# A change to a kernel

A Trainium2 kernel in raw Bass. Each change is traced through the code before it is run; then its result is given, and at the end why.

## The inputs

From the reference program:

~~~python
D_MODEL = 1024
BATCH = 1
SEQ = 256
DEPTH = 2
MEM_LEN = 256
GRID_W = 64
CHUNK = 128
Q_BLOCK = 128
EPS = 1e-6
GM_GROUPS = 4
GM_GROUP_DIM = 128
GM_WIDTH = GM_GROUPS * GM_GROUP_DIM
HEAD_DIM = 64
N_Q_HEADS = 8
N_KV_HEADS = 2
Q_PER_KV = N_Q_HEADS // N_KV_HEADS
ATT_WIDTH = N_Q_HEADS * HEAD_DIM
KV_WIDTH = N_KV_HEADS * HEAD_DIM
ROPE_THETA = 10000.0
MIX_WIDTH = GM_WIDTH + ATT_WIDTH
IN_WIDTH = 2 * GM_WIDTH + ATT_WIDTH + 2 * KV_WIDTH
SPLITS = (GM_WIDTH, 2 * GM_WIDTH, 2 * GM_WIDTH + ATT_WIDTH, 2 * GM_WIDTH + ATT_WIDTH + KV_WIDTH)
X_HEADS = 4
X_HEAD_DIM = D_MODEL // X_HEADS
N_EXPERTS = 16
EC_FACTOR = 2
EXPERT_FF = 1024
RWKV_HEADS = 8
RWKV_HEAD_DIM = 64
RWKV_DIM = RWKV_HEADS * RWKV_HEAD_DIM
DECAY_LORA = 64
ICLR_LORA = 64
GATE_LORA = 128
LNX_EPS = 64e-5
MLA_HEADS = 8
QK_NOPE_DIM = 64
QK_ROPE_DIM = 32
V_HEAD_DIM = 64
Q_LORA_RANK = 256
KV_LORA_RANK = 128
NEG_INF = -1e30
FFN_DIM = 2816
CONV_WIDTH = 3
NORM_EPS = 1e-6
MAX_POS_OFFSET = 1024
def setup_inputs(seed=0):
    out = dict(first_inputs(seed))
    for name, value in second_inputs(seed + 1).items():
        if name != "x":
            out[name + "_2"] = value
    return out
def setup_inputs(seed=0):
    import zlib
    import numpy as np
    out = dict(_drawn_inputs(seed))
    spreads = {}
    factors = {'xattn_norm_g': 4.088,
     'attn_norm_2': 2.767,
     'iclr_base_2': 2.971,
     'lnx_w_2': 6.483,
     'lnx_b_2': 6.608,
     'q_norm_2': 8.0,
     'kv_norm_2': 7.12,
     'conv_b_2': 3.676,
     'final_norm_2': 7.883,
     'ffn_norm_2': 2.969}
    for name, (base, spread) in spreads.items():
        noise = np.random.default_rng([zlib.crc32(name.encode()), seed]).standard_normal(out[name].shape)
        drawn = base * np.exp(spread * noise) if base else spread * noise
        out[name] = jnp.asarray(drawn.astype(out[name].dtype))
    for name, factor in factors.items():
        out[name] = (out[name] * factor).astype(out[name].dtype)
    return out
~~~

## The kernel

This version passes the check below. Parts that the changes do not touch are left out, as marked.

~~~python
import math
import numpy as np
import concourse.bass as bass
from concourse import mybir
from concourse.alu_op_type import AluOpType as ALU
F32 = mybir.dt.float32
I32 = mybir.dt.int32
U32 = mybir.dt.uint32
ACT = mybir.ActivationFunctionType
AX = mybir.AxisListType
P = 128
D = 1024
KD = D // P
T = 256
NT = T // P
L = 2
EPS = 1e-6
BANK = 512
GM_W, GM_G = 512, 4
NQ, NKV, HD = 8, 2, 64
HEADS_QK = NQ + NKV
XH, XD = 4, 256
E, CAP, FF = 16, 32, 1024
RW = 512
PAIRS = RW // P
CH = 32
NCH = T // CH
CT = P // CH
# ... lines 29 to 33 left out
FFN = 2816
NF = FFN // P
NUP = NF // 2
LNX_EPS = 64e-5
SLOTS = 6
SLAB = 4096
# ... lines 40 to 63 stand in the diff
    for name, width in (("ident", P), ("head_sum", P), ("ones", P), ("cos1", NT * HD // 2), ("sin1", NT * HD // 2),
                        ("iota_row", T), ("iota_col", NT), ("expert_diag", E), ("causal", 2 * P),
                        ("low16", P), ("up16", P), ("low32x", P), ("up32", P), ("up32d", P),
                        ("scan", T), ("freq", PE_D // 2), ("eps", 64), ("neg_half", 1), ("kk_eps", 1),
# ... lines 68 to 75 left out
        at, width = CONST_COLS[name]
# ... lines 77 to 107 left out
    cols, at = {}, 0
# ... lines 109 to 144 left out
def group(name, pre=(), first=(), mid=(), second=(), post=()):
    GROUPS[name] = (pre, first, mid, second, post)
# ... lines 147 to 156 left out
group("norm_xn", pre=[("m_xn", 2)], first=[("h1_xn", 2), ("v_norm", 2), ("br_xn", 4), ("h2_xn", 2), ("h3_xn", 2)],
      second=[("n1_xn", 2), ("l_norm", 4), ("n2_xn", 2)])
group("norm_T", pre=[("m_T", 4)], first=[("h1_T", 4), ("br_T", 4), ("h2_T", 4), ("h3_T", 4)],
      second=[("n1_T", 4), ("l_T", 2), ("n2_T", 4)])
group("norm_cols_a", pre=[("m_cols_a", 4)], first=[("h1_cols_a", 4), ("br_cols_a", 4), ("h2_cols_a", 4), ("h3_cols_a", 4)],
      second=[("n1_cols_a", 4), ("l_cols", 3), ("n2_cols_a", 4)])
group("norm_cols_d", pre=[("m_cols_d", 4)], first=[("h1_cols_d", 4), ("br_cols_d", 4), ("h2_cols_d", 4), ("h3_cols_d", 4)],
      second=[("n1_cols_d", 4), ("n2_cols_d", 4)])
# ... lines 165 to 187 left out
    group(n, first=[(n, E)])
group("dn_full", first=[("dn_full", 2 * E)])
group("rope_dve", mid=[("rope_ang", 1)])
group("rope_act", mid=[("rope_set", 2)])
group("rw_pe", second=[("rw_full", 7), ("lat_full", 2), ("lora_full", 4), ("kk_full", 2)])
group("rw_act", second=[("rw_scaled", 14), ("lora_in", 1), ("lora_sig", 8), ("kk_root", 2), ("decays", 3)])
group("rw_dve", second=[("mu_set", 1), ("rw_cols", 14), ("lat_rows", 2), ("kk_sq", 1), ("log_w", 1), ("log_c", 4), ("c_less", 1)])
# ... lines 195 to 208 stand in the diff
group("ffn_act", second=[("up_act", NUP)])
class Signals:
    def __init__(self, nc, ctx):
        self.of = {}
# ... lines 213 to 224 left out
    def at(self, signal, l, k=None):
        sem, base, per, at, n = self.of[signal]
        k = n if k is None else k
        return sem, l * per + (base + at) + k
    def prev(self, signal, l):
        sem, base, per, at, n = self.of[signal]
# ... lines 231 to 235 left out
def allocate(nc, ctx):
    m = Memory(nc)
    def sb(name, *shape, dt=F32):
        return ctx.enter_context(nc.sbuf_tensor(name, [P, *shape], dt))
    m.ring = sb("ring", SLOTS, SLAB)
    m.x = sb("x", NT, D)
    m.xn = sb("xn", NT, D)
    m.hT = sb("hT", KD, T)
# ... lines 244 to 251 left out
    m.ps = ctx.enter_context(nc.psum_tensor("ps", [P, 8, BANK], F32))
    m.landed = [ctx.enter_context(nc.semaphore(f"slab_landed{s}")) for s in range(SLOTS)]
    m.free = [ctx.enter_context(nc.semaphore(f"slab_free{s}")) for s in range(SLOTS)]
    m.s = Signals(nc, ctx)
    m.at, m.prev = m.s.at, m.s.prev
    def const(name):
        at, width = CONST_COLS[name]
        return m.con[:, at:at + width]
    m.const = const
    m.ident = const("ident")
    def par(cols, name):
        at, width = cols[name]
# ... lines 264 to 266 left out
    used = [0]
    def view(*shape, at=None):
        n = int(np.prod(shape))
        if at is not None:
            used[0] = at
        a = m.area[:, used[0]:used[0] + n]
        used[0] += n
        assert used[0] <= AREA, used[0]
        if len(shape) == 1:
            return a
        names = "abcd"[:len(shape)]
        return a.rearrange(f"p ({' '.join(names)}) -> p {' '.join(names)}", **dict(zip(names[1:], shape[1:])))
# ... lines 279 to 286 left out
    m.merged = view(NT, 2 * GM_W)
# ... lines 288 to 292 left out
    m.gates, m.slots = view(CAP), view(CAP)
# ... lines 294 to 299 left out
    m.R, m.K, m.V = view(PAIRS, T, at=0), view(PAIRS, T), view(PAIRS, T)
    m.wa, m.gg = view(T), view(T)
    m.lat = view(NT, LAT)
    after_lat = used[0]
# ... lines 304 to 307 left out
    m.arp, m.btp, m.ktp, m.vtp = view(NT, 2, P), view(NT, P), view(NT, P), view(NT, P)
    m.rb = flat[:, 0:512].rearrange("p (a t b) -> p a t b", a=2, t=NT)
    m.WU = flat[:, 512:1024].rearrange("p (t w h b) -> p t w h b", t=NT, w=2, h=2)
    m.H = flat[:, 1024:2048].rearrange("p (n b) -> p n b", b=P)
    m.btok, m.kvtok = view(NT, P), view(2, NT, P)
    m.mat = {n: view(2, NT, P) for n in ("D", "DT", "D2", "D2T", "ID", "X", "Arb", "Aak", "Ark")}
    m.G, m.S = view(NCH, P), view(NCH - 2, P)
    m.QT = m.mat["Aak"][:, 0]
    m.yaT = m.V
    m.latT = view(3, T, at=after_lat)
    m.qm, m.km, m.vm = view(NT, MH + 1, QKD), view(NT, MH, QKD), view(NT, RW)
    m.pm = view(MH, T)
    m.qmT, m.kmT = view(MH, T), view(MH, T)
# ... lines 321 to 329 stand in the diff
    m.fin = view(D, at=12288)
    return m
def slab(m, slot, k, n):
    return m.ring[:, slot, 0:k * n].rearrange("p (k n) -> p k n", n=n)
def act_squares(m, act, src, junk, sums, scale, done):
    for s, j, c in zip(src, junk, sums):
# ... lines 336 to 340 left out
def pe_columns(m, src, full):
    for b in range(4):
        for k in range(2):
            for t in range(NT):
                ins = m.nc.tensor.transpose(m.ps[:, b, k * T + t * P:k * T + (t + 1) * P],
                                            src[:, t, (2 * b + k) * P:(2 * b + k + 1) * P], m.ident)
        ins.then_inc(full, 1)
# ... lines 348 to 359 left out
def dve_scale_rows(m, dst, src, rstd, done):
    for t in range(NT):
        m.nc.vector.tensor_scalar(dst[:, t, :], src[:, t, :], rstd[:, t:t + 1], None, ALU.mult).then_inc(done, 1)
def pe_rows(m, pe, out, lhs, w, ks, k0, start, stop):
    ins = None
# ... lines 365 to 370 left out
    ins = None
    for i, k in enumerate(ks):
        ins = m.nc.tensor.matmul(out, w[:, k, c:c + P], rhs[:, k, :], start=i == 0, stop=i == len(ks) - 1)
# ... lines 374 to 390 left out
    at = CONST_COLS["eps"][0] + eps
# ... lines 392 to 435 left out
def tensor_first(m, pe, l):
    nc, ps, at = m.nc, m.ps, m.at
    mm = nc.tensor.matmul
    def weights(i, k=KD, n=BANK):
        landed1(m, pe, l, i)
        return slab(m, PLAN1[i].slot, k, n)
    def used(i):
        return m.free[PLAN1[i].slot]
# ... lines 444 to 448 left out
    def into_residual(first, full):
        for j in range(4):
            w = weights(first + j, 4)
            nh, kh = j // 2, j % 2
# ... lines 453 to 463 left out
    release = []
    def free_released(ins):
        ins.then_inc(used(release.pop()), 1)
# ... lines 467 to 489 left out
    for b in range(3):
        for i in range(2):
            for t in range(NT):
                if b < 2:
                    h = 2 * (2 * b + i)
                    src = m.rot[:, t, h:h + 2, :].rearrange("p a b -> p (a b)")
                else:
                    src = m.kd[:, t, i].rearrange("p a b -> p (a b)")
# ... lines 498 to 585 left out
def tensor_experts(m, pe, l, release, free_released, columns_of):
    nc, ps, at = m.nc, m.ps, m.at
    mm = nc.tensor.matmul
# ... lines 589 to 598 left out
        ins = nc.tensor.transpose(ps[0:E, 6, t * P:(t + 1) * P], m.aff[:, t, :], m.ident)
# ... lines 600 to 603 left out
        ins = nc.tensor.transpose(ps[:, 6, i * E:(i + 1) * E], m.rep[0:E, i].rearrange("p g c -> p (g c)"), m.ident[0:E, 0:E])
# ... lines 605 to 607 left out
    for nh in range(2):
        for t in range(NT):
            mm(ps[:, 4 + 2 * nh + t, :], m.ident, m.x[:, t, nh * BANK:(nh + 1) * BANK], start=True, stop=False,
               skip_group_check=True)
    w = [slab(m, s, KD, BANK) for s in range(SLOTS)]
    with pe.Fori(0, E) as e:
# ... lines 614 to 636 left out
        for nh in range(2):
# ... lines 638 to 646 left out
        for nh in range(2):
            pe.wait_ge(m.s("dn_rows_a" if nh == 0 else "dn_rows_d"), n)
            for t in range(NT):
                ins = mm(ps[:, 4 + 2 * nh + t, :], m.pick[:, t * P:(t + 1) * P], m.dn[:, nh, :], start=False, stop=True,
                         skip_group_check=True)
# ... lines 652 to 658 left out
def two(bank):
    return bank.rearrange("p (a b) -> p a b", b=T)
# ... lines 661 to 663 left out
def scalar_first(m, act, l):
    nc, ps, at, s = m.nc, m.ps, m.at, m.s
    go = nc.scalar.activation
# ... lines 667 to 693 left out
    for t in range(NT):
        act.wait_ge(*at("at_rows", l, t + 1))
        for br in range(2):
            part = slice(br * GM_W, (br + 1) * GM_W)
# ... lines 698 to 734 left out
    at, s = m.at, m.s
# ... lines 736 to 744 left out
def add_into_x(m, dve, full, base, done):
    for i in range(4):
        nh, t = i // 2, i % 2
# ... lines 748 to 761 left out
def vector_mix(m, dve, l):
    v, ps, at, s = m.nc.vector, m.ps, m.at, m.s
# ... lines 764 to 804 left out
        ins = v.tensor_copy(m.kd[:, t], m.rot[:, t, NQ:, :].unsqueeze(2).to_broadcast([P, NKV, 2, HD]))
# ... lines 806 to 808 left out
    for t in range(NT):
        dve.wait_ge(*at("mix_full", l, t + 1))
        for g in range(GM_G):
            part = slice(g * P, (g + 1) * P)
# ... lines 813 to 835 left out
    for t in range(NT):
        for br in range(2):
            part = slice(br * GM_W, (br + 1) * GM_W)
# ... lines 839 to 843 left out
    v, ps, at, s = m.nc.vector, m.ps, m.at, m.s
# ... lines 845 to 867 left out
def vector_route(m, dve, l):
    v, ps, at, s = m.nc.vector, m.ps, m.at, m.s
# ... lines 870 to 890 left out
    slots, gates = m.slots[0:E], m.gates[0:E]
# ... lines 892 to 903 left out
def vector_experts(m, dve, l):
    v, ps, at, s = m.nc.vector, m.ps, m.at, m.s
# ... lines 906 to 918 left out
    for i in range(4):
        nh, t = i // 2, i % 2
        v.tensor_copy(m.x[:, t, nh * BANK:(nh + 1) * BANK], ps[:, 4 + i, :]).then_inc(s("x_routed"), 1)
# ... lines 922 to 931 left out
def sync_second(m, sp, l):
    d = m.d
    after_first = [L * n for n in HELD1_LAYER]
    def free(i):
        g = PLAN2[i]
        ring_wait(m, sp, g.slot, l * HELD2[g.slot] + (after_first[g.slot] + g.held))
    def load(i, dst, src):
        sp.dma_start(dst, src).then_inc(m.landed[PLAN2[i].slot], 16)
# ... lines 940 to 952 left out
    for j in range(4):
        whole(W_GATES + j, "w_in_2", SHIFT_TILES * P + LAT + j * BANK)
    whole(W_ORW, "w_out_rwkv_2", 0, k=4, n=D)
    whole(W_OMLA, "w_out_mla_2", 0, k=4, n=D)
    for j in range(2):
        whole(W_OUT2 + j, "w_out_2", j * BANK)
# ... lines 959 to 968 stand in the diff
    a = KD * (KVL + PE_D)
    b = a + MH * 2 * NOPE
    return (r[:, 0:a].rearrange("p (k n) -> p k n", k=KD), r[:, a:b].unsqueeze(1),
            r[:, b:b + 2 * MH * QKD].rearrange("p (k n) -> p k n", k=2))
def up_slab(m, i):
    return m.ring[:, PLAN2[i].slot].rearrange("p (g k n) -> p g k n", g=2, k=KD)
def tensor_second(m, pe, l):
    nc, ps, at, s = m.nc, m.ps, m.at, m.s
    mm = nc.tensor.matmul
    release = []
    def landed(i):
        g = PLAN2[i]
        pe.wait_ge(m.landed[g.slot], l * LANDED2[g.slot] + (L * LANDED1_LAYER[g.slot] + g.landed))
    def weights(i, k=KD, n=BANK):
        landed(i)
        return slab(m, PLAN2[i].slot, k, n)
    def used(i):
        return m.free[PLAN2[i].slot]
    def free_released(ins):
        if release:
            ins.then_inc(used(release.pop()), 1)
    def tile_products(out, w, c, rhs, ks):
        for i, k in enumerate(ks):
            ins = mm(out, w[:, k, c:c + P], rhs[:, k, :], start=i == 0, stop=i == len(ks) - 1)
            if i == 0:
                free_released(ins)
        return ins
# ... lines 996 to 1014 left out
        for part, w_part, c0 in ((slice(0, QL), w, QL), (slice(QL, LAT), keys, 0)):
# ... lines 1016 to 1025 left out
    for b in range(4):
        rows = slice(64 * (b // 2), 64 * (b // 2) + 64)
        for i in range(2):
            tile = 2 * (b % 2) + i
            ins = mm(half_bank(m, (5, 6, 7, 0)[b], i), up[rows, tile * P:(tile + 1) * P], m.wa[rows, :], start=True, stop=True)
            if i == 0:
                free_released(ins)
        ins.then_inc(s("lora_full"), 1)
# ... lines 1034 to 1068 stand in the diff
        release.append(W_OUT2 + nh)
    norm_columns("n2")
    for j in range(NUP):
        landed(W_UP + j)
        w = up_slab(m, W_UP + j)
        if j >= 4:
            pe.wait_ge(*at("up_act", l, j - 3))
        for part in range(2):
            for c in range(2):
                ins = tile_products(half_bank(m, (2 * j + part) % 8, c), w[:, part], c * P, m.hT, range(KD))
# ... lines 1079 to 1085 stand in the diff
            nh, t = b // 2, b % 2
            for i in range(n):
                k = 4 * j + i
                ins = mm(ps[:, 4 + b, :], m.act[:, k, t * P:(t + 1) * P], w[:, i, nh * BANK:(nh + 1) * BANK],
# ... lines 1090 to 1100 stand in the diff
    nc, ps, s = m.nc, m.ps, m.s
    mm = nc.tensor.matmul
    M = m.mat
    count = pair_counter(m, l, p)
    units = [(h, t) for h in range(2) for t in range(NT)]
    def unit(b, h, t):
        return ps[:, b, (2 * h + t) * P:(2 * h + t + 1) * P]
    def products(b, lhs, rhs):
# ... lines 1109 to 1121 stand in the diff
                if lhs is None:
                    ins = mm(ps[:, b + h, t * P:(t + 1) * P], m.arp[r, t, 0, :], m.btp[r, t, :], start=True, stop=True)
                else:
# ... lines 1125 to 1156 stand in the diff
    pe.wait_ge(*count("u_rows", 1))
    for h, t in units:
# ... lines 1159 to 1164 stand in the diff
                r = slice(c * CH, (c + 1) * CH)
                lhs, rhs = ((m.WU[r, t, 0], m.btok[r, t, :]), (m.btok[r, t, :], m.WU[r, t, 1]),
                            (m.kvtok[r, 0, t, :], m.kvtok[r, 1, t, :]))[part]
                flat = lambda a: a.rearrange("p h b -> p (h b)") if len(a.shape) == 3 else a
# ... lines 1169 to 1199 stand in the diff
    def head_sums(b0, src, signal):
        for b in range(2):
            mm(ps[:, b0 + b, :], head_sum, src[:, 2 * b:2 * b + 2, :], start=True, stop=True).then_inc(s(signal), 1)
    pe.wait_ge(*at("y_cols", l))
    head_sums(0, m.y, "gn_full")
    pe.wait_ge(*at("bonus_in", l))
    head_sums(4, m.A, "bonus_full")
    pe.wait_ge(*at("gateup_in", l))
    up = m.par2("gate_up")
    for b in range(2):
# ... lines 1210 to 1215 stand in the diff
def tensor_mla(m, pe, l, used):
    nc, ps, at, s = m.nc, m.ps, m.at, m.s
    mm = nc.tensor.matmul
    _, kv_up, q_up = lat_slab(m)
    pe.wait_ge(*at("l_norm", l))
    for b, tiles in ((0, (0, 1)), (1, (2,))):
        for i, c in enumerate(tiles):
            for t in range(NT):
                ins = nc.tensor.transpose(ps[:, b, i * T + t * P:i * T + (t + 1) * P], m.lat[:, t, c * P:(c + 1) * P], m.ident)
        ins.then_inc(s("l_T"), 1)
    pe.wait_ge(*at("l_cols", l))
    pe.wait_ge(*at("ya_cols", l))
    for t in range(NT):
        for b, c0, c1 in ((2, 0, BANK), (3, BANK, MH * QKD)):
            for k in range(2):
                ins = mm(ps[:, b + 2 * t, 0:c1 - c0], m.latT[:, k, t * P:(t + 1) * P], q_up[:, k, c0:c1], start=k == 0, stop=k == 1)
            ins.then_inc(s("q2_full"), 1)
    for t in range(NT):
        for i in range(2):
            mm(ps[:, (6, 0)[t] + i, :], m.latT[:, 2, t * P:(t + 1) * P], kv_up[:, 0, i * BANK:(i + 1) * BANK], start=True, stop=True)\
                .then_inc(s("kv2_full"), 1)
    pe.wait_ge(*at("qk2_rot", l))
    pe.wait_ge(*at("kv2_rows", l))
    for b in range(8):
        for i in range(2):
            h = 2 * (b % 4) + i
            for t in range(NT):
                src = (m.qm if b < 4 else m.km)[:, t, h, :]
                ins = nc.tensor.transpose(ps[0:QKD, b, i * T + t * P:i * T + (t + 1) * P], src, m.ident)
                if b == 0 and i == 0 and t == 0:
                    ins.then_inc(used(W_LAT), 1)
        ins.then_inc(s("qk2_T"), 1)
    pe.wait_ge(*at("qk2_cols_a", l))
    pe.wait_ge(*at("qk2_cols_d", l))
# ... lines 1250 to 1287 left out
def scalar_second(m, act, l):
    nc, ps, at, s = m.nc, m.ps, m.at, m.s
    go = nc.scalar.activation
# ... lines 1291 to 1310 left out
    for b in range(2):
        act.wait_ge(*at("kk_full", l, b + 1))
        go(m.rs[:, 2 * b:2 * b + 2, :], two(ps[:, 1 + b, :]), ACT.Sqrt, bias=m.const("kk_eps")).then_inc(s("kk_root"), 1)
    act.wait_ge(*at("c_less", l))
    go(m.LW, m.LW, ACT.Exp).then_inc(s("decays"), 1)
    go(m.E1, m.C, ACT.Exp).then_inc(s("decays"), 1)
    act.wait_ge(*at("decays", l, 2))
    go(m.C, m.C, ACT.Exp, scale=-1.0).then_inc(s("decays"), 1)
    with act.Fori(0, PAIRS) as p:
        scalar_pair(m, act, l, p)
    for b in range(2):
        act.wait_ge(*at("y_mid", l, b + 1))
        go(m.LW[:, 2 * b:2 * b + 2, :], m.y[:, 2 * b:2 * b + 2, :], ACT.Square, scale=HD ** -0.5).then_inc(s("gn_sq"), 1)
    for b in range(2):
        act.wait_ge(*at("var_full", l, b + 1))
        go(m.C[:, 2 * b:2 * b + 2, :], two(ps[:, 2 + b, :]), ACT.Sqrt, bias=m.const("lnx_eps")).then_inc(s("gn_root"), 1)
# ... lines 1327 to 1329 left out
        for i, part in enumerate((slice(0, QL), slice(QL, QL + KVL))):
# ... lines 1331 to 1333 left out
    for c in range(3):
# ... lines 1335 to 1337 left out
        go(m.latT[:, c, :], half_bank(m, c // 2, c % 2), ACT.Copy, scale=gain).then_inc(s("l_cols"), 1)
    for i in range(4):
        act.wait_ge(*at("kv2_full", l, i + 1))
        heads = ps[:, (6, 7, 0, 1)[i], :].rearrange("p (h d) -> p h d", d=2 * NOPE)
        half = slice(4 * (i % 2), 4 * (i % 2) + 4)
        go(m.km[:, i // 2, half, 0:NOPE], heads[:, :, 0:NOPE], ACT.Copy).then_inc(s("kv2_rows"), 1)
        go(m.vm[:, i // 2, (i % 2) * 256:(i % 2 + 1) * 256].rearrange("p (h d) -> p h d", d=NOPE), heads[:, :, NOPE:], ACT.Copy)\
            .then_inc(s("kv2_rows"), 1)
    for b in range(4):
        act.wait_ge(*at("qk2_T", l, b + 1))
        go(m.qmT[0:QKD, 2 * b:2 * b + 2, :], two(ps[0:QKD, b, :]), ACT.Copy).then_inc(s("qk2_cols_a"), 1)
    for t in range(NT):
# ... lines 1350 to 1352 left out
        for h in range(MH):
            go(m.pm[:, h, 0:(t + 1) * P], mla_scores(m, t)[:, h, :], ACT.Exp, bias=col(S_MAX + MH * t + h), scale=QKD ** -0.5,
               accum_out=col(S_SUM + MH * t + h)).then_inc(s("s2_exp"), 1)
        if t:
            act.wait_ge(*at("o2_full", l, 1))
# ... lines 1358 to 1366 stand in the diff
        act.wait_ge(*at("up_full", l, 2 * j + 1))
        if j >= 2:
            act.wait_ge(*at("up_act", l, j - 1))
        for c in range(2):
            f = 2 * j + c
            go(m.cb[:, j % 2, c, :], half_bank(m, 2 * j % 8, c), ACT.Identity, bias=m.par2("conv_b")[:, f:f + 1],
               scale=m.par2("conv_w")[:, 2 * NF + f:2 * NF + f + 1]).then_inc(s("up_base"), 1)
        act.wait_ge(*at("up_conv", l, j + 1))
        go(m.cb[:, j % 2], m.cb[:, j % 2], ACT.Gelu).then_inc(s("up_gelu"), 1)
def mla_prob_columns(m, op, t, j, *args):
    n = (4, 2)[t]
    src = m.ps[:, (2, 4)[t] + j, :].rearrange("p (h k b) -> p h k b", h=n, b=P)
    return op(m.pmT[:, n * j:n * j + n, 0:t + 1, :], src, *args)
def scalar_pair(m, act, l, p):
    ps, s, M = m.ps, m.s, m.mat
    count = pair_counter(m, l, p)
    def copy(wait, dst, src, done):
        act.wait_ge(*count(*wait))
        return m.nc.scalar.activation(dst, src, ACT.Copy).then_inc(s(done), 1)
    def units(b):
        return ps[:, b, :].rearrange("p (h t b) -> p h t b", h=2, t=NT)
    copy(("tok_T", 2), m.kvtok, ps[:, 1, :].rearrange("p (a t b) -> p a t b", a=2, t=NT), "tok_a")
# ... lines 1389 to 1400 stand in the diff
    pool.dma_start(m.par[:, 0:NPAR2], m.d["par2"][bass.ds(l, 1)].rearrange("l p n -> p (l n)")).then_inc(s("par2_loaded"), 16)
    gpsimd_rstd(m, pool, at("n1_sq", l), 0, 2, 0, s("n1_rstd"))
    gpsimd_rstd(m, pool, at("l_sq", l), 10, 4, 0, s("l_rstd"))
    gpsimd_rstd(m, pool, at("n2_sq", l), 0, 2, 0, s("n2_rstd"))
    pool.dma_start(m.fin, m.d["fix"][:, KD + D:KD + 2 * D]).then_inc(s("fin2_loaded"), 16)
def vector_rope(m, dve):
# ... lines 1407 to 1421 left out
    for part in (c1, c2, 2 * math.pi - c1 - c2):
# ... lines 1423 to 1432 left out
    v.tensor_scalar(cos, cos, -1.0, math.pi / 2, ALU.mult, ALU.add).then_inc(m.s("rope_ang"), 1)
def tiles_bc(par):
    return bc(par, T)
def vector_second(m, dve, l):
    v, ps, at, s = m.nc.vector, m.ps, m.at, m.s
    stt = v.scalar_tensor_tensor
    dve.wait_ge(*at("par2_loaded", l))
    v.tensor_scalar(m.stat[:, S_MU:S_MU + SHIFT_TILES], m.par2("mu"), -1.0, 1.0, ALU.mult, ALU.add).then_inc(s("mu_set"), 1)
    vector_norm(m, dve, l, "n1", m.par2("attn_g"))
    for i in range(SHIFT_TILES):
        dve.wait_ge(*at("rw_scaled", l, i // 2 * 2 + 2))
        dst = shift_tile(m, i)
        stt(dst[:, 1:], half_bank(m, (4, 5, 6, 7, 0, 1, 2)[i // 2], i % 2)[:, 0:T - 1], m.par2("mu")[:, i:i + 1], dst[:, 1:],
            ALU.mult, ALU.add).then_inc(s("rw_cols"), 1)
# ... lines 1447 to 1456 left out
    for i in range(PAIRS):
        v.tensor_tensor_scan(m.C[:, i, :], m.const("scan"), m.LW[:, i, :], 0.0, ALU.mult, ALU.add).then_inc(s("log_c"), 1)
# ... lines 1459 to 1473 left out
    v.memset(m.stat[:, 254:255], 0.0)
    with dve.Fori(0, PAIRS) as p:
        vector_pair(m, dve, l, p)
# ... lines 1477 to 1489 stand in the diff
        dve.wait_ge(*at("up_base", l, 2 * j + 2))
        for back in (1, 2):
            for c in range(2):
                f = (2 - back) * NF + 2 * j + c
                dst = m.cb[:, j % 2, c, back:]
                ins = stt(dst, half_bank(m, 2 * j % 8, c)[:, 0:T - back], m.par2("conv_w")[:, f:f + 1], dst, ALU.mult, ALU.add)
# ... lines 1496 to 1499 left out
        dve.wait_ge(*at("up_full", l, 2 * j + 2))
# ... lines 1501 to 1503 left out
def vector_pair(m, dve, l, p):
    v, ps, s, M = m.nc.vector, m.ps, m.s, m.mat
    tt = v.tensor_tensor
    count = pair_counter(m, l, p)
    def wait(signal, k):
        dve.wait_ge(*count(signal, k))
    def mine(a):
        return a[:, bass.ds(p, 1), :].rearrange("p o (t b) -> p (o t) b", b=P)
    def units(b):
        return ps[:, b, :].rearrange("p (h t b) -> p h t b", h=2, t=NT)
    def masked(name, b, part, mask):
        src = ps[:, b:b + 2, 0:NT * P].rearrange("p h (t b) -> p h t b", t=NT) if part is None else \
            ps[:, b:b + 2, :].rearrange("p h (t w b) -> p h t w b", t=NT, w=2)[:, :, :, part, :]
        for h in range(2):
            ins = tt(M[name][:, h], src[:, h], m.const(mask).unsqueeze(1).to_broadcast([P, NT, P]), ALU.mult)
        ins.then_inc(s("prod_masked"), 1)
    v.scalar_tensor_tensor(m.arp[:, :, 0, :], mine(m.KK), -1.0, mine(m.LW), ALU.mult, ALU.mult).then_inc(s("pair_in"), 1)
    tt(m.btp, mine(m.A), mine(m.C), ALU.mult).then_inc(s("pair_in"), 1)
    tt(m.ktp, mine(m.K), mine(m.C), ALU.mult).then_inc(s("pair_in"), 1)
    v.tensor_copy(m.vtp, mine(m.V)).then_inc(s("pair_in"), 1)
    tt(m.arp[:, :, 1, :], mine(m.R), mine(m.E1), ALU.mult).then_inc(s("pair_in"), 1)
    wait("tok_T", 1)
    v.tensor_copy(m.rb.rearrange("p h t b -> p t h b")[:, :, :, 0:HD], ps[:, 0, 0:T].rearrange("p (t h b) -> p t h b", t=NT, h=2))\
# ... lines 1527 to 1551 stand in the diff
    tt(M["D2T"], units(0), M["D2"], ALU.add).then_inc(s("inv_d"), 1)
    wait("inv_full", 8)
    v.tensor_copy(M["D"], units(1)).then_inc(s("inv_d"), 1)
# ... lines 1555 to 1560 stand in the diff
        for h in range(2):
            r = slice(h * HD, (h + 1) * HD)
            for t in range(NT):
                out = dst[r, t * CT:(t + 1) * CT, r]
                src = ps[r, 0:CT, t * T + w * P + h * HD:t * T + w * P + (h + 1) * HD]
# ... lines 1566 to 1581 stand in the diff
    def banks(b):
        return ps[:, b:b + 2, :].rearrange("p b (a n) -> p (b a) n", n=T)
    tt(m.A, m.R, m.K, ALU.mult)
    dve.drain()
    tt(m.A, m.A, tiles_bc(m.par2("r_k")), ALU.mult).then_inc(s("bonus_in"), 1)
    for b in range(2):
        dve.wait_ge(*at("gn_full", l, b + 1))
        yb = m.y[:, 2 * b:2 * b + 2, :]
        v.scalar_tensor_tensor(yb, two(ps[:, b, :]), -1.0 / HD, yb, ALU.mult, ALU.add).then_inc(s("y_mid"), 1)
# ... lines 1591 to 1602 left out
    for b in range(2):
        dve.wait_ge(*at("gateup_full", l, b + 1))
        tt(m.yaT[:, 2 * b:2 * b + 2, :], m.y[:, 2 * b:2 * b + 2, :], two(ps[:, 6 + b, :]), ALU.mult).then_inc(s("ya_cols"), 1)
def vector_mla(m, dve, l):
    v, ps, at, s = m.nc.vector, m.ps, m.at, m.s
    tt = v.tensor_tensor
    dve.wait_ge(*at("l_rstd", l))
    for t in range(NT):
        for i, part in enumerate((slice(0, QL), slice(QL, QL + KVL))):
            c = 74 + 2 * t + i
            v.tensor_scalar(m.lat[:, t, part], m.lat[:, t, part], m.stat[:, c:c + 1], None, ALU.mult).then_inc(s("l_norm"), 1)
    pe_part = slice(NOPE, QKD)
    dve.wait_ge(*at("ya_cols", l))
    v.tensor_copy(m.qm[:, :, MH, pe_part], m.lat[:, :, QL + KVL:])
    for i in range(4):
        t, c0, c1 = i // 2, (0, BANK)[i % 2], (BANK, MH * QKD)[i % 2]
        dve.wait_ge(*at("q2_full", l, i + 1))
        v.tensor_copy(m.qm[:, t].rearrange("p h d -> p (h d)")[:, c0:c1], ps[:, 2 + i, 0:c1 - c0]).then_inc(s("q2_rows"), 1)
    dve.wait_ge(*at("q2_rows", l))
# ... lines 1622 to 1635 left out
        v.tensor_copy(m.kmT[0:QKD, 2 * b:2 * b + 2, :], two(ps[0:QKD, 4 + b, :])).then_inc(s("qk2_cols_d"), 1)
# ... lines 1637 to 1656 left out
        v.tensor_copy(m.o2T[:, :, t * P:(t + 1) * P], ps[:, t, :].rearrange("p (i b) -> p i b", b=P)).then_inc(s("o2_cols"), 1)
# ... lines 1658 to 1674 left out
def build(nc, d, out):
    from contextlib import ExitStack
    with ExitStack() as ctx:
# ... lines 1678 to 1681 left out
        def _(sp):
# ... lines 1683 to 1689 left out
        def _(pool):
# ... lines 1691 to 1698 left out
        def _(act):
# ... lines 1700 to 1708 left out
        def _(dve):
# ... lines 1710 to 1718 left out
        def _(pe):
# ... lines 1720 to 1736 left out
~~~

## The check

Each version is built for the chip and then run in the instruction-level simulator with its race detector on. The run must end, and the outputs must be finite and agree with the reference within bounds. A version can fail by a data race, a semaphore race, a deadlock, NaN or inf, wrong values, a read of memory that it has not written, or a refusal by the build. The simulator fills memory that was never written with NaN and refuses most reads of bytes that still belong to an earlier tile. The race detector takes semaphore waits and drains, with what follows from them, as order. Queue order serves between TensorE's matmuls and transposes, except in the row-tile case below; on another engine it does not order a compute instruction's write after an earlier compute instruction's read, whatever the distance. It also counts as data races, when nothing orders them, two engines on one PSUM bank and 32-partition quadrant, reads included; two matmuls from different row tiles of one tiling mode into one bank and quadrant; and two Pool instructions in which different Q7 cores both read or both write the same 16 partitions, the cores being counted from each operand's start partition. A wait on an engine's compute instruction covers its earlier compute instructions. Most reads of SBUF or PSUM bytes last written under another tensor's name are refused, padding included.

## Change 1, to the kernel above

~~~diff
--- before.py
+++ after.py
@@ -40,24 +40,24 @@
 class Slab:
     def __init__(self, slot, landed, held):
         self.slot, self.landed, self.held = slot, landed, held
-def ring_plan(dmas):
+def ring_plan(slabs):
     landed, held = [0] * SLOTS, [0] * SLOTS
     plan = []
-    for i, n in enumerate(dmas):
-        s = i % SLOTS
+    for s, n in slabs:
         landed[s] += 16 * n
         plan.append(Slab(s, landed[s], held[s]))
         held[s] += 1
     return plan, landed, held
-DENSE1 = [1] * 18
-PLAN1, LANDED1, HELD1 = ring_plan(DENSE1)
+PLAN1, LANDED1, HELD1 = ring_plan([(i % SLOTS, 1) for i in range(18)])
 W_IN1, W_OUT1, W_XQ, W_XK, W_XV, W_XO = 0, 4, 8, 10, 12, 14
 LANDED1_LAYER = [n + 16 * E for n in LANDED1]
 HELD1_LAYER = [n + E for n in HELD1]
-DENSE2 = [1] * 4 + [3] + [1] * 4 + [1, 1] + [1] * 2 + [2] * 11 + [1] * 6
-PLAN2, LANDED2, HELD2 = ring_plan(DENSE2)
-W_IN2, W_LAT, W_GATES, W_ORW, W_OMLA, W_OUT2, W_UP, W_DN = 0, 4, 5, 9, 10, 11, 13, 24
-assert len(DENSE1) % SLOTS == 0 and len(DENSE2) % SLOTS == 0
+SG_SLOT = SLOTS - 1
+NDN = -(-NF // 4)
+PLAN2, LANDED2, HELD2 = ring_plan(
+    [(s, 1) for s in (0, 1, 2, 3)] + [(4, 3)] + [(s, 1) for s in (0, 1, 2, 3, 0, 1, 2, 3)] +
+    [((4 + i) % SLOTS, 2) for i in range(NUP)] + [((4 + NUP + i) % SLOTS, 1) for i in range(NDN)])
+W_IN2, W_LAT, W_GATES, W_ORW, W_OMLA, W_OUT2, W_UP, W_DN = 0, 4, 5, 9, 10, 11, 13, 13 + NUP
 CONST_COLS = {}
 def _const_layout():
     at = 0
@@ -195,14 +195,14 @@
 for n, c in (("pair_in", 5), ("tok_T", 2), ("tok_d", 2), ("tok_a", 1), ("prod_full", 3), ("prod_masked", 7), ("inv_full", 11),
              ("inv_a", 4), ("inv_d", 7), ("u_full", 1), ("u_rows", 1), ("wu_full", 1), ("wu_rows", 1), ("gh_full", 1),
              ("gh_set", 4), ("q_full", 1), ("q_set", 1), ("state_full", NCH - 2), ("state_set", NCH - 2), ("y_full", 1),
-             ("y_cols", 1)):
+             ("y_cols", 1), ("gates_full", 2), ("gates_sig", 2)):
     group(n, second=[(n, c * PAIRS)])
 group("gn_pe", second=[("gn_full", 2), ("bonus_full", 2), ("gateup_full", 2), ("var_full", 2)])
 group("gn_act", second=[("gateup_in", 1), ("gn_sq", 2), ("gn_root", 2)])
 group("gn_dve", second=[("bonus_in", 1), ("y_mid", 2), ("ya_cols", 2)])
-group("mla_pe", second=[("q2_full", 4), ("kv2_full", 4), ("qk2_T", 8), ("gates_full", 8), ("br2_full", 8), ("up_full", 2 * NUP)])
-group("mla_act", second=[("kv2_rows", 8), ("qk2_cols_a", 4), ("gates_sig", 8)])
-group("mla_dve", second=[("q2_rows", 4), ("qk2_rot", 1), ("qk2_cols_d", 4), ("merged", 4)])
+group("mla_pe", second=[("q2_full", 4), ("kv2_full", 4), ("qk2_T", 8), ("br2_full", 8), ("merged_T", 4), ("up_full", 2 * NUP)])
+group("mla_act", second=[("kv2_rows", 8), ("qk2_cols_a", 4), ("merged_cols_a", 2)])
+group("mla_dve", second=[("q2_rows", 4), ("qk2_rot", 1), ("qk2_cols_d", 4), ("merged", 4), ("merged_cols_d", 2)])
 group("ffn_base", second=[("up_base", 2 * NUP)])
 group("ffn_gelu", second=[("up_gelu", NUP)])
 group("ffn_conv", second=[("up_conv", NUP)])
@@ -321,9 +321,8 @@
     m.pmT = m.xn[:, :, :].rearrange("p t (h k b) -> p (t h) k b", k=2, b=P)
     m.o2T = m.K
     m.pe_tmp = view(4, NT * (MH + 1) * PE_D // 2)
-    m.sg = view(2, KD, T, at=after_lat)
-    m.m1 = view(2, BANK)
-    m.mT = m.xn[:, :, :].rearrange("p a (b c) -> p (a b) c", c=T)
+    m.sg = m.ring[:, SG_SLOT].rearrange("p (t n) -> p t n", t=NT)
+    m.m1 = view(2, BANK, at=after_lat)
     m.rope_tmp = view(4, NT * PE_D // 2, at=0)
     m.act = view(NF, T, at=0)
     m.cb = view(2, 2, T)
@@ -959,10 +958,12 @@
     for j in range(NUP):
         i = W_UP + j
         free(i)
+        if j == 1:
+            sp.wait_ge(*m.at("merged", l))
         w = layer("w_ffn_up_2")
         for part in range(2):
             load(i, up_slab(m, i)[:, part], w[:, :, part * FFN + j * T:part * FFN + (j + 1) * T])
-    for j in range(6):
+    for j in range(NDN):
         whole(W_DN + j, "w_ffn_down_2", 0, k=min(4, NF - 4 * j), n=D, k0=4 * j)
 def lat_slab(m):
     r = m.ring[:, PLAN2[W_LAT].slot]
@@ -1034,35 +1035,34 @@
     pe.wait_ge(*at("kk_sq", l))
     for b in range(2):
         mm(ps[:, 1 + b, :], m.const("head_sum"), m.sq[:, 2 * b:2 * b + 2, :], start=True, stop=True).then_inc(s("kk_full"), 1)
+    for j in range(4):
+        landed(W_GATES + j)
     with pe.Fori(0, PAIRS) as p:
         tensor_pair(m, pe, l, p)
-    tensor_rwkv_out(m, pe, l)
+    release += [W_GATES + j for j in range(4)]
+    tensor_rwkv_out(m, pe, l, free_released)
     tensor_mla(m, pe, l, used)
-    for j in range(4):
-        w = weights(W_GATES + j)
-        if j == 0:
-            pe.wait_ge(*at("o2_cols", l))
-        for c in range(4):
-            ins = tile_products(half_bank(m, 2 * j + c // 2, c % 2), w, c * P, m.hT, range(KD))
-            if c % 2:
-                ins.then_inc(s("gates_full"), 1)
-        release.append(W_GATES + j)
-    pe.wait_ge(*at("ya_cols", l))
+    pe.wait_ge(*at("o2_cols", l))
     for j, src in ((0, m.yaT), (1, m.o2T)):
         w = weights((W_ORW, W_OMLA)[j], 4, D)
-        for i in range(KD):
-            if i % 2 == 0:
-                pe.wait_ge(*at("gates_sig", l, 4 * j + i // 2 + 1))
-            ins = tile_products(half_bank(m, 4 * j + i // 2, i % 2), w, i * P, src, range(4))
-            if i % 2:
-                ins.then_inc(s("br2_full"), 1)
+        for i in range(4):
+            nh, t = i // 2, i % 2
+            for k in range(4):
+                ins = mm(ps[:, 4 * j + i, :], src[:, k, t * P:(t + 1) * P], w[:, k, nh * BANK:(nh + 1) * BANK],
+                         start=k == 0, stop=k == 3)
+                if k == 0:
+                    free_released(ins)
+            ins.then_inc(s("br2_full"), 1)
         release.append((W_ORW, W_OMLA)[j])
     pe.wait_ge(*at("merged", l))
+    pe_columns(m, m.xn, s("merged_T"))
+    pe.wait_ge(*at("merged_cols_a", l))
+    pe.wait_ge(*at("merged_cols_d", l))
     for nh in range(2):
         w = weights(W_OUT2 + nh)
         for t in range(NT):
             for k in range(KD):
-                ins = mm(ps[:, 4 + 2 * nh + t, :], m.mT[:, k, t * P:(t + 1) * P], w[:, k, :], start=k == 0, stop=k == KD - 1)
+                ins = mm(ps[:, 4 + 2 * nh + t, :], m.hT[:, k, t * P:(t + 1) * P], w[:, k, :], start=k == 0, stop=k == KD - 1)
                 if k == 0:
                     free_released(ins)
             ins.then_inc(s("out3_full"), 1)
@@ -1079,7 +1079,7 @@
             ins.then_inc(s("up_full"), 1)
         release.append(W_UP + j)
     pe.wait_ge(*at("up_act", l))
-    for j in range(6):
+    for j in range(NDN):
         n = min(4, NF - 4 * j)
         w = weights(W_DN + j, n, D)
         for b in range(4):
@@ -1090,11 +1090,11 @@
                          start=k == 0, stop=k == NF - 1)
                 if i == 0:
                     free_released(ins)
-            if j == 5:
+            if j == NDN - 1:
                 ins.then_inc(s("down_full"), 1)
-        if j < 5:
+        if j < NDN - 1:
             ins.then_inc(used(W_DN + j), 1)
-    mm(ps[:, 0, 0:32], m.ident, m.ident[:, 0:32], start=True, stop=True).then_inc(used(W_DN + 5), 1)
+    mm(ps[:, 0, 0:32], m.ident, m.ident[:, 0:32], start=True, stop=True).then_inc(used(W_DN + NDN - 1), 1)
 def half_bank(m, b, i):
     return m.ps[:, b, i * T:(i + 1) * T]
 def tensor_pair(m, pe, l, p):
@@ -1109,13 +1109,25 @@
         for h, t in units:
             ins = mm(unit(b, h, t), lhs[:, h, t, :], rhs[:, h, t, :], start=True, stop=True)
         ins.then_inc(s("inv_full"), 1)
+    gates = iter([(t, k) for t in range(NT) for k in range(KD)])
+    def fill(n):
+        for _ in range(n):
+            t, k = next(gates)
+            ins = mm(ps[:, 6 + t, :], m.hT[:, k, t * P:(t + 1) * P],
+                     m.ring[:, bass.ds(p, 1), k * BANK:(k + 1) * BANK].rearrange("p o n -> p (o n)"),
+                     start=k == 0, stop=k == KD - 1)
+            if k == KD - 1:
+                ins.then_inc(s("gates_full"), 1)
     pe.wait_ge(*count("pair_in", 5))
     for b, pair in ((0, (m.arp[:, :, 0, :], m.btp)), (1, (m.ktp, m.vtp))):
         for i, src in enumerate(pair):
             for t in range(NT):
                 ins = nc.tensor.transpose(ps[:, b, i * T + t * P:i * T + (t + 1) * P], src[:, t, :], m.ident)
         ins.then_inc(s("tok_T"), 1)
-    for b, lhs in ((6, None), (2, m.btp), (4, m.ktp)):
+    for b, lhs in ((2, m.btp), (4, m.ktp), (0, None)):
+        if lhs is None:
+            pe.wait_ge(*count("tok_a", 1))
+            pe.wait_ge(*count("tok_d", 2))
         for t in range(NT):
             for h in range(2):
                 r = slice(h * HD, (h + 1) * HD)
@@ -1125,32 +1137,37 @@
                     ins = mm(ps[:, b + h, t * T:(t + 1) * T], lhs[r, t, :], m.arp[r, t].rearrange("p a b -> p (a b)"),
                              start=True, stop=True)
         ins.then_inc(s("prod_full"), 1)
-    pe.wait_ge(*count("prod_masked", 2))
-    pe.wait_ge(*count("tok_a", 1))
-    pe.wait_ge(*count("tok_d", 2))
+    fill(2)
+    pe.wait_ge(*count("prod_masked", 4))
     products(0, M["DT"], M["D"])
     products(1, M["D"], M["DT"])
+    fill(1)
     pe.wait_ge(*count("inv_a", 1))
     pe.wait_ge(*count("inv_d", 1))
     products(0, M["D2T"], M["D2"])
     products(1, M["D2"], M["D2T"])
-    pe.wait_ge(*count("prod_masked", 4))
-    products(6, M["D2T"], M["ID"])
+    pe.wait_ge(*count("prod_masked", 5))
+    products(2, M["D2T"], M["ID"])
+    fill(1)
     pe.wait_ge(*count("inv_a", 2))
     pe.wait_ge(*count("inv_d", 2))
-    products(7, M["D"], M["DT"])
+    products(3, M["D"], M["DT"])
     pe.wait_ge(*count("prod_masked", 7))
     for h, t in units:
         ins = mm(ps[:, 4, (2 * h + t) * HD:(2 * h + t + 1) * HD], M["Aak"][:, h, t, :], m.kvtok[:, 1, t, h * HD:(h + 1) * HD],
                  start=True, stop=True)
     ins.then_inc(s("u_full"), 1)
+    fill(1)
     pe.wait_ge(*count("inv_d", 4))
     products(0, M["D"], M["D2"])
+    fill(1)
     pe.wait_ge(*count("inv_d", 5))
     products(1, M["ID"], M["D2T"])
-    products(6, M["D2T"], M["ID"])
+    products(2, M["D2T"], M["ID"])
+    fill(1)
     pe.wait_ge(*count("inv_d", 6))
-    products(7, M["X"], M["D"])
+    products(3, M["X"], M["D"])
+    fill(1)
     pe.wait_ge(*count("inv_a", 4))
     products(0, M["DT"], M["D2"])
     pe.wait_ge(*count("inv_d", 7))
@@ -1159,6 +1176,9 @@
         ins = mm(unit(5, h, t), M["D"][:, h, t, :], m.rb[:, h, t, :], start=True, stop=True)
     ins.then_inc(s("wu_full"), 1)
     pe.wait_ge(*count("wu_rows", 1))
+    for h, t in units:
+        ins = mm(ps[h * HD:(h + 1) * HD, 4, t * P:(t + 1) * P], m.WU[:, t, 0, h, :], M["Arb"][:, h, t, :], start=True, stop=True)
+    ins.then_inc(s("q_full"), 1)
     for t in range(NT):
         for part in range(3):
             for c in range(CT):
@@ -1169,31 +1189,33 @@
                 at = t * T + (0 if part == 0 else P)
                 ins = mm(ps[:, c, at:at + P], flat(lhs), flat(rhs), start=part != 2, stop=part != 1)
     ins.then_inc(s("gh_full"), 1)
-    for h, t in units:
-        ins = mm(ps[h * HD:(h + 1) * HD, 6, t * P:(t + 1) * P], m.WU[:, t, 0, h, :], M["Arb"][:, h, t, :], start=True, stop=True)
-    ins.then_inc(s("q_full"), 1)
+    pe.wait_ge(*count("q_set", 1))
     for part in range(2):
         for h, t in units:
             lhs = m.WU[:, t, 1, h, :] if part == 0 else m.kvtok[:, 1, t, h * HD:(h + 1) * HD]
-            mm(ps[h * HD:(h + 1) * HD, (4, 7)[t], 0:P], lhs, M["Arb" if part == 0 else "Ark"][:, h, t, :],
+            mm(ps[h * HD:(h + 1) * HD, 4 + t, 0:P], lhs, M["Arb" if part == 0 else "Ark"][:, h, t, :],
                start=part == 0, stop=False, skip_group_check=True)
+    pe.wait_ge(*count("gates_sig", 1))
+    fill(2)
     pe.wait_ge(*count("gh_set", 4))
-    pe.wait_ge(*count("q_set", 1))
     for c in range(1, NCH):
         state = m.H[:, 0, :] if c == 1 else m.S[:, c - 2, :]
         if c > 1:
             pe.wait_ge(*count("state_set", c - 1))
         if c < NCH - 1:
-            mm(ps[:, 5, (c % 4) * P:(c % 4 + 1) * P], m.G[:, c, :], state, start=True, stop=True).then_inc(s("state_full"), 1)
+            mm(ps[:, 0, (c % 4) * P:(c % 4 + 1) * P], m.G[:, c, :], state, start=True, stop=True).then_inc(s("state_full"), 1)
         t, r = c // CT, slice((c % CT) * CH, (c % CT + 1) * CH)
-        ins = mm(ps[:, (4, 7)[t], r], state, m.QT[:, t, r], start=False, stop=True, skip_group_check=True)
-    ins.then_inc(s("y_full"), 1)
+        ins = mm(ps[:, 4 + t, r], state, m.QT[:, t, r], start=False, stop=True, skip_group_check=True)
+        if c == NCH - 1:
+            ins.then_inc(s("y_full"), 1)
+        else:
+            fill(1)
 def pair_counter(m, l, p):
     def count(signal, k):
         per = m.s.of[signal][4] // PAIRS
         return m.at(signal, l, p * per + k)
     return count
-def tensor_rwkv_out(m, pe, l):
+def tensor_rwkv_out(m, pe, l, free_released):
     ps, at, s = m.ps, m.at, m.s
     mm = m.nc.tensor.matmul
     head_sum = m.const("head_sum")
@@ -1210,6 +1232,8 @@
         for i in range(2):
             tile = 2 * b + i
             ins = mm(half_bank(m, 6 + b, i), up[:, tile * P:(tile + 1) * P], m.gg, start=True, stop=True)
+            if i == 0:
+                free_released(ins)
         ins.then_inc(s("gateup_full"), 1)
     pe.wait_ge(*at("gn_sq", l))
     head_sums(2, m.LW, "var_full")
@@ -1358,9 +1382,9 @@
         for j in range(t + 1):
             act.wait_ge(*at("p2_T", l, (1, 3 + j)[t]))
             mla_prob_columns(m, go, t, j, ACT.Copy).then_inc(s("p2_cols_a"), 1)
-    for b in range(8):
-        act.wait_ge(*at("gates_full", l, b + 1))
-        go(m.sg[:, b // 4, 2 * (b % 4):2 * (b % 4) + 2, :], two(ps[:, b, :]), ACT.Sigmoid).then_inc(s("gates_sig"), 1)
+    for b in (0, 1):
+        act.wait_ge(*at("merged_T", l, b + 1))
+        go(m.hT[:, 2 * b:2 * b + 2, :], two(ps[:, b, :]), ACT.Copy).then_inc(s("merged_cols_a"), 1)
     norm_squares(m, act, at("h_mixed", l), s("n2_sq"))
     act_columns(m, act, m.hT, m.par2("ffn_g"), *at("n2_T", l, 0), s("n2_cols_a"))
     for j in range(NUP):
@@ -1389,12 +1413,15 @@
     copy(("inv_full", 1), M["D2"], units(0), "inv_a")
     copy(("inv_full", 3), M["D"], units(0), "inv_a")
     copy(("u_full", 1), m.rb[:, :, :, HD:], ps[:, 4, 0:4 * HD].rearrange("p (h t b) -> p h t b", h=2, t=NT), "u_rows")
-    copy(("inv_full", 9), M["DT"], units(6), "inv_a")
+    copy(("inv_full", 9), M["DT"], units(2), "inv_a")
     copy(("inv_full", 10), M["D2"], units(7), "inv_a")
     act.wait_ge(*count("wu_full", 1))
     for h in range(2):
         ins = m.nc.scalar.activation(m.WU[:, :, :, h, :], units(5)[:, h].rearrange("p t (w b) -> p t w b", w=2), ACT.Copy)
     ins.then_inc(s("wu_rows"), 1)
+    for t in range(NT):
+        act.wait_ge(*count("gates_full", t + 1))
+        m.nc.scalar.activation(m.sg[:, t, bass.ds(p * BANK, BANK)], ps[:, 6 + t, :], ACT.Sigmoid).then_inc(s("gates_sig"), 1)
 def gpsimd_second(m, pool, l):
     at, s = m.at, m.s
     pool.wait_ge(*m.prev("h_ffn", l))
@@ -1477,13 +1504,17 @@
     vector_rwkv_out(m, dve, l)
     vector_mla(m, dve, l)
     dve.wait_ge(*at("gates_sig", l))
-    for b in range(4):
-        dve.wait_ge(*at("br2_full", l, 4 + b + 1))
+    for i in range(4):
+        nh, t = i // 2, i % 2
+        dve.wait_ge(*at("br2_full", l, 4 + i + 1))
         for j in range(2):
-            v.tensor_tensor(two(m.m1[:, j, :]), m.sg[:, j, 2 * b:2 * b + 2, :], two(ps[:, 4 * j + b, :]), ALU.mult)
+            v.tensor_tensor(m.m1[:, j, :], m.sg[:, t, j * D + nh * BANK:j * D + (nh + 1) * BANK], ps[:, 4 * j + i, :], ALU.mult)
         dve.drain()
-        v.tensor_tensor(m.mT[:, 2 * b:2 * b + 2, :], two(m.m1[:, 0, :]), two(m.m1[:, 1, :]), ALU.add).then_inc(s("merged"), 1)
+        v.tensor_tensor(m.xn[:, t, nh * BANK:(nh + 1) * BANK], m.m1[:, 0, :], m.m1[:, 1, :], ALU.add).then_inc(s("merged"), 1)
         dve.drain()
+    for b in (2, 3):
+        dve.wait_ge(*at("merged_T", l, b + 1))
+        v.tensor_copy(m.hT[:, 2 * b:2 * b + 2, :], two(ps[:, b, :])).then_inc(s("merged_cols_d"), 1)
     add_into_x(m, dve, *at("out3_full", l, 0), s("h_mixed"))
     vector_norm(m, dve, l, "n2", m.par2("ffn_g"))
     for j in range(NUP):
@@ -1527,25 +1558,24 @@
         .then_inc(s("tok_d"), 1)
     v.tensor_copy(m.btok, ps[:, 0, T:].rearrange("p (t b) -> p t b", t=NT)).then_inc(s("tok_d"), 1)
     wait("prod_full", 1)
-    masked("D", 6, None, "low16")
-    wait("prod_full", 2)
     masked("DT", 2, 0, "up16")
-    wait("prod_masked", 1)
+    wait("prod_full", 3)
+    masked("D", 0, None, "low16")
+    wait("prod_masked", 2)
     tt(M["ID"].rearrange("p h t b -> p (h t) b"), M["D"].rearrange("p h t b -> p (h t) b"),
        m.ident.unsqueeze(1).to_broadcast([P, 2 * NT, P]), ALU.add).then_inc(s("prod_masked"), 1)
-    masked("X", 6, None, "low32x")
+    masked("X", 0, None, "low32x")
     wait("inv_full", 2)
     v.tensor_copy(M["D2T"], units(1)).then_inc(s("inv_d"), 1)
-    wait("prod_full", 3)
-    masked("Aak", 4, 0, "up32")
+    masked("Arb", 2, 1, "up32d")
     wait("inv_full", 4)
     v.tensor_copy(M["DT"], units(1)).then_inc(s("inv_d"), 1)
+    masked("Aak", 4, 0, "up32")
+    masked("Ark", 4, 1, "up32d")
     wait("inv_full", 5)
-    tt(M["ID"], units(6), M["ID"], ALU.add).then_inc(s("inv_d"), 1)
-    masked("Arb", 2, 1, "up32d")
-    masked("Ark", 4, 1, "up32d")
+    tt(M["ID"], units(2), M["ID"], ALU.add).then_inc(s("inv_d"), 1)
     wait("inv_full", 6)
-    tt(M["D2"].rearrange("p h t b -> p (h t) b"), ps[:, 7, :].rearrange("p (u b) -> p u b", b=P),
+    tt(M["D2"].rearrange("p h t b -> p (h t) b"), ps[:, 3, :].rearrange("p (u b) -> p u b", b=P),
        m.ident.unsqueeze(1).to_broadcast([P, 2 * NT, P]), ALU.add).then_inc(s("inv_d"), 1)
     wait("inv_d", 4)
     wait("inv_full", 7)
@@ -1555,6 +1585,8 @@
     wait("inv_full", 11)
     wait("inv_d", 6)
     tt(M["D"], units(0), M["D"], ALU.add).then_inc(s("inv_d"), 1)
+    wait("q_full", 1)
+    tt(m.QT, ps[:, 4, 0:T].rearrange("p (t b) -> p t b", t=NT), m.arp[:, :, 1, :], ALU.add).then_inc(s("q_set"), 1)
     wait("gh_full", 1)
     ends = m.E1[:, bass.ds(p, 1), CH - 1::CH].rearrange("p o (t c) -> p (o t) c", t=NT)
     for w, dst in ((0, m.G), (1, m.H)):
@@ -1566,16 +1598,14 @@
                 other = m.ident[r, r].unsqueeze(1).to_broadcast([HD, CT, HD]) if w == 0 else bc(ends[r, t], HD)
                 ins = tt(out, src, other, ALU.add if w == 0 else ALU.mult)
             ins.then_inc(s("gh_set"), 1)
-    wait("q_full", 1)
-    tt(m.QT, ps[:, 6, 0:T].rearrange("p (t b) -> p t b", t=NT), m.arp[:, :, 1, :], ALU.add).then_inc(s("q_set"), 1)
     wait("gh_set", 4)
     for c in range(1, NCH - 1):
         wait("state_full", c)
         end = m.E1[:, bass.ds(p, 1), (c + 1) * CH - 1]
-        v.scalar_tensor_tensor(m.S[:, c - 1, :], ps[:, 5, (c % 4) * P:(c % 4 + 1) * P], end, m.H[:, c, :], ALU.mult, ALU.add)\
+        v.scalar_tensor_tensor(m.S[:, c - 1, :], ps[:, 0, (c % 4) * P:(c % 4 + 1) * P], end, m.H[:, c, :], ALU.mult, ALU.add)\
             .then_inc(s("state_set"), 1)
     wait("y_full", 1)
-    v.tensor_scalar(mine(m.y), ps[:, 4:8:3, 0:P], 1.0, None, ALU.mult).then_inc(s("y_cols"), 1)
+    v.tensor_scalar(mine(m.y), ps[:, 4:6, 0:P], 1.0, None, ALU.mult).then_inc(s("y_cols"), 1)
 def vector_rwkv_out(m, dve, l):
     v, ps, at, s = m.nc.vector, m.ps, m.at, m.s
     tt = v.tensor_tensor
~~~

### Trace

1. Hunks, in the diff's order.
 - Ring plan: slots become explicit. W_IN2 takes 0-3, W_LAT 4, W_GATES 0-3, W_ORW 0, W_OMLA 1, W_OUT2 2-3, and W_UP starts at slot 4.
 - Groups: `gates_full` and `gates_sig` become 2 per pair; `merged_T`, `merged_cols_a` and `merged_cols_d` are new.
 - Views: `m.sg` lies in ring slot 5, `m.m1` at `after_lat`, and `m.mT` is gone.
 - `sync_second`: waits for `merged` before W_UP+1.
 - `tensor_second`: gates move into the pair loop, four releases are appended at once, and the branch products become rows.
 - `tensor_pair`: `fill` into banks 6/7; inverse products in banks 0-3; state in bank 0; y in banks 4/5.
 - `tensor_rwkv_out`: takes `free_released`.
 - `scalar_second`, `scalar_pair`, `vector_second`, `vector_pair`: matching reads and waits.

2. Fill count. The calls before `gates_sig` are 2+1+1+1+1+1+1 = 8, which is t=0, k=0..7, bank 6. Then `fill(2)` plus one for each of c=1..6 gives 8, which is t=1, bank 7. The total of 16 equals NT*KD, so the iterator is not exhausted and `gates_full` rises by 2 per pair. This agrees with the group's count.

3. Gate banks. Can PE overwrite bank 6 or 7 while ACT reads it? PE writes bank 7 only after `count("gates_sig", 1)`. That increment comes after ACT's bank 6 read and, for p>0, after its earlier bank 7 read. The next pair's bank 6 fill follows the previous pair's same wait. After the loop, `gateup_full` writes banks 6/7 after `gateup_in`, which ACT increments after its last sigmoid. Closed.

4. Masks. DVE increments `prod_masked` in the order DT 1, D 2, ID 3, X 4, Arb 5, Aak 6, Ark 7.
 - `products(0, DT, D)` waits for 4, so bank 0 and 1 reads are finished.
 - `products(2, D2T, ID)` waits for 5, so Arb's read of banks 2/3 is finished.
 - `u_full` into bank 4 waits for 7.
 - Cycle question: DVE reaches Arb after `inv_full` 2, and PE gives 2 after `prod_masked` 4. DVE reaches 7 after `inv_full` 4, which needs only `inv_a` 1 and `inv_d` 1. No cycle here.

5. Inverse products, counted: banks 0,1 give `inv_full` 1,2; banks 0,1 give 3,4; bank 2 gives 5; bank 3 gives 6; bank 0 gives 7; bank 1 gives 8; bank 2 gives 9; bank 3 gives 10; bank 0 gives 11. ACT's copy at 9 now uses `units(2)`, which matches. At 10 the line is still `copy(("inv_full", 10), M["D2"], units(7), "inv_a")`, while the product is `products(3, M["X"], M["D"])`. D2 therefore receives old contents of bank 7. For p=0 these are the lora products of `(5, 6, 7, 0)[b]`, and for p>0 the previous pair's gate products. Is that a race or an unwritten read? PE wrote bank 7 earlier in its own order, and ACT's wait for `inv_full` 10 covers those writes. The next bank 7 write comes after `gates_sig`. So it is ordered and written, but wrong: `products(0, DT, D2)` adds it into D. This is a value fault.

6. Remaining pair banks.
 - `q_full` goes into bank 4 after `wu_rows`, which ACT gives after its `u_rows` read of bank 4.
 - The gh products use banks 0-3, whose last intended readers precede `inv_d` 7.
 - y is started in banks 4/5 after `q_set` and `wu_rows`; its `start` matmuls for h=0 and h=1 touch different quadrants, so the zero regions described in the Trainium skill's PSUM page do not clash.
 - State in bank 0 waits for `gh_set` 4 and then each `state_set`.
 - DVE reads y from `ps[:, 4:6, 0:P]`, which matches. Closed.

7. `m.sg` in slot 5. The second half's first load there is W_UP+1, held behind `merged`, and DVE gives `merged` after reading sg. In l=0 the expert weights were the slot's last use, and in l=1 a W_UP or W_DN slab was. The size NT*2048 = 4096 equals SLAB. Closed.

8. Slab release. `release += [W_GATES + j for j in range(4)]` puts W_GATES+0..+3 at the end of the list, and `ins.then_inc(used(release.pop()), 1)` takes the last entry. Which entries are released before W_ORW is needed?
 - In `tensor_rwkv_out`, `for b in range(2)` with `if i == 0: free_released(ins)` makes two calls. The first pops W_GATES+3 (slot 3), the second W_GATES+2 (slot 2).
 - `tensor_mla(m, pe, l, used)` has no access to `release`. Its printed increment is `used(W_LAT)`, slot 4. Part of its body is left out, but the diff does not alter it.
 - The branch loop then begins with `w = weights((W_ORW, W_OMLA)[j], 4, D)`, that is, `landed(W_ORW)`, before any product of that loop.

9. Does W_ORW's load depend on W_GATES+0? In the plan for slot 0, W_IN2+0 has held 0, W_GATES+0 held 1 and W_ORW held 2. SP calls `free(i)`, passing `l * HELD2[0] + (after_first[0] + 2)` to `ring_wait`. That helper's body is left out, but its argument is the number of earlier holders of the slot. Free increments on slot 0 in this layer are one for W_IN2+0 and one for W_GATES+0. Only the first has been made: the list still ends in W_GATES+0, W_GATES+1.

10. Numbers for l=0, relative to the end of the first half. `free[0]` = 1 and SP needs 2. PE needs `landed[0]` = 48 (16 per slab, third slab) and has 32. The increments that would release W_GATES+1 and then +0 sit on the matmuls at i=0 and i=1 of the W_ORW products, after PE's wait. PE waits for SP's load and SP waits for PE's release. The removed code appended one slab at a time and popped it in the next slab's first product, so an older slab was always released before it was needed. Entries left over in `release` could not help, since `pop` takes from the end.

11. Can another engine break the circle? ACT and DVE do not increment `m.free` in any printed line, and later slabs on SP queue behind W_ORW. The circle stands on every schedule.

12. Later places. `merged_T` is written from `m.xn` after all of `merged`. ACT copies banks 0,1 and DVE banks 2,3 into hT, and PE waits for both before reading hT. W_DN has NDN = 6 slabs (22/4 rounded up), as before. No other fault is found.

13. Ranking. The stale bank 7 read gives finite wrong numbers in the first pair but raises nothing by itself, and outputs are compared only after a run that ends. The run does not end: in layer 0 of the second half PE waits on slot 0's landing while SP waits on slot 0's release. The traced accesses before that point are ordered, so the forecast is a hang.

Verdict before the run: it deadlocks (chance of passing: 2 in 100).

### Result

The version failed with a data race.

~~~text
PsumBankConflict: PSUM bank conflict (core 0): PE WRITE(ps) and the earlier Activation READ(ps) both use PSUM bank 7, partitions 0-31, and nothing orders them: the earlier instruction is Activation instruction #333 and engine PE is only synchronized with Activation instructions through #332.
Prior Instruction I-1055 : ACT Activation out=[dt.float32@ring_set:R[Activation_tmp_1053][[24576, 128], [1, 512]]] in=[dt.float32@ps_set+3584:[[4096, 128], [1, 512]], 0, 1, 0] func=ActivationFunctionType.Sigmoid  update:S[gates_sig]++1
Current Instruction I-3865 :  PE Matmult out=[dt.float32@ps_set+3584:[[4096, 128], [1, 256]]] in=[dt.float32@area_set+3328:[[18100, 128], [1, 256]], dt.float32@par_set+917:[[1828, 128], [1, 128]]] start_tensor_calc=True stop_tensor_calc=True tile_size=(128, 128) tile_position=(0, 0)  update:S[slab_free2]++1
~~~

## Trying a fix

The PE write is the `b == 1`, `i == 0` gate-up product of `tensor_rwkv_out`, with pop increment `slab_free2`. The Activation read, #333, is the last sigmoid of bank 7; PE is ordered only through #332. `fill` writes bank 7 second, and PE waits for `count("gates_sig", 1)` alone. Step 3 trusts `gateup_in`, whose increment is left out; its place before `gn_sq` in `gn_act` makes it likely precede the pair loop. Moving the sigmoids into `scalar_pair` opened this. PE needs the layer's full `gates_sig` before the gate-up products; the next pair's bank 7 fill is already covered. Two faults still hide: the stale `units(7)` of step 5 must be `units(3)`, and steps 8 to 10 hold, so the four releases must be appended in reverse for slots 0 and 1 to come free first.

~~~diff
--- before.py
+++ after.py
@@ -1040,5 +1040,5 @@
     with pe.Fori(0, PAIRS) as p:
         tensor_pair(m, pe, l, p)
-    release += [W_GATES + j for j in range(4)]
+    release += [W_GATES + j for j in reversed(range(4))]
     tensor_rwkv_out(m, pe, l, free_released)
     tensor_mla(m, pe, l, used)
@@ -1228,4 +1228,5 @@
     head_sums(4, m.A, "bonus_full")
     pe.wait_ge(*at("gateup_in", l))
+    pe.wait_ge(*at("gates_sig", l))
     up = m.par2("gate_up")
     for b in range(2):
@@ -1415,5 +1416,5 @@
     copy(("u_full", 1), m.rb[:, :, :, HD:], ps[:, 4, 0:4 * HD].rearrange("p (h t b) -> p h t b", h=2, t=NT), "u_rows")
     copy(("inv_full", 9), M["DT"], units(2), "inv_a")
-    copy(("inv_full", 10), M["D2"], units(7), "inv_a")
+    copy(("inv_full", 10), M["D2"], units(3), "inv_a")
     act.wait_ge(*count("wu_full", 1))
     for h in range(2):
~~~

The full `gates_sig` count covers both sigmoids of the last pair, and ACT reaches it without anything from after the pair loop, so no circle forms. The reversed list frees W_GATES+0 and +1 in the gate-up products and +2 and +3 in the W_ORW products, before each slot is needed. `units(3)` is read before `inv_a` 4, ahead of the gh products in bank 3. What remains is a fault in later code that the stop hid, above all around the shared ring slot 5. Chance of passing: 84 in 100.

The patched version passed the check.

The run confirms that the three hunks together give an ordered, ending run with values in bounds; the patched version was not run on a chip. The `gates_sig` wait cures the race; it stands before both banks' gate-up products, though only those in bank 7 need it. No run tested the reversed list or `units(3)` alone, so their need rests on the code. The place of `gateup_in` was a guess at left-out lines, marked likely; the message bears it out, since PE had passed the `gateup_in` wait and was still ordered only through #332, one instruction short of the sigmoid.

## Why change 1 failed

The deciding rule is in the check and in the Trainium skill's PSUM page: two engines on one bank and quadrant need order. `y_cols` and `bonus_in` do not supply it, since they come from DVE, which waits for `gates_sig` only after `vector_mla`.

Before the change, bank 7's last readers in a pair were ACT's copy into `M["D2"]`, covered by PE's wait for `inv_a` 4, and DVE's read of y, covered by `y_cols`. The sigmoids came after `tensor_mla`.

By that page an overlap on a chip raises `PSUM_COLLISION` and spoils the read, and an early write would destroy unread gates. Whether the two meet in time is not run.

The trace in hindsight. Step 3 went wrong. It closed with "after `gateup_in`, which ACT increments after its last sigmoid". That order was assumed: the printed `scalar_second` goes straight from `scalar_pair(m, act, l, p)` to the `y_mid` wait and the `gn_sq` increment. Step 13's "accesses before that point are ordered" fell with it.

The circle of steps 8 to 11 comes later in PE's program, so the race is met first. Its counts hold: two pops before W_ORW's wait, W_GATES+0 still held. It follows from the code, but no run showed it. The patched version lacks it, because the reversed list makes those two pops W_GATES+0 and W_GATES+1.

Step 5's stale `units(7)` is a genuine value fault by the code, not run alone; the patched version reads `units(3)`.

To carry over. When a loop gains a new reader of a PSUM bank, find for every other engine's next access to that bank and quadrant, in the next trip or after the loop, an order that covers the last read before it, and check where the waited signal is incremented rather than inferring it from its name.
